# A change to a kernel

A Trainium2 kernel in raw Bass. Each change is traced through the code before it is run; then its result is given, and at the end why.

## The inputs

From the reference program:

~~~python
D_MODEL = 1024
BATCH = 1
SEQ = 256
DEPTH = 2
CONV_WIDTH = D_MODEL // 2
CONV_GROUPS = 8
CONV_KERNEL = 31
N_HEADS = 8
HEAD_DIM = 64
N_KV_HEADS = 2
GQA = N_HEADS // N_KV_HEADS
ATTN_WIDTH = N_HEADS * HEAD_DIM
KV_WIDTH = N_KV_HEADS * HEAD_DIM
MIX_WIDTH = CONV_WIDTH + ATTN_WIDTH
N_BRANCH = 3
IN_WIDTH = 2 * CONV_WIDTH + ATTN_WIDTH + 6 * KV_WIDTH + N_HEADS * N_BRANCH
CMP_BLOCK = 32
CMP_STRIDE = 16
CMP_HIDDEN = 256
SEL_BLOCK = 64
SEL_TOPK = 8
WINDOW = 512
Q_BLOCK = 128
FORCE_BONUS = 1e4
NEG_INF = -1e30
D_FF = 2816
N_EXPERTS = 8
TOP_K = 2
D_FF_EXPERT = 3584
N_DENSE = (DEPTH + 1) // 2
N_MOE = DEPTH // 2
EPS = 1e-6
kernel_name = "hymba_conformer_nsa_moe_block"
_drawn_inputs = setup_inputs
def setup_inputs(seed: int = 0) -> dict:
    key = jax.random.key(seed)
    ks = jax.random.split(key, 32)
    def nrm(k, shape, scale):
        return jax.random.normal(k, shape, jnp.float32) * scale
    L, Dh = DEPTH, HEAD_DIM
    return {
        "x": nrm(ks[0], (BATCH, SEQ, D_MODEL), 1.0),
        "attn_norm_g": 1.0 + nrm(ks[1], (L, D_MODEL), 0.02),
        "w_in": nrm(ks[2], (L, D_MODEL, IN_WIDTH), D_MODEL ** -0.5),
        "conv_dw_w": nrm(ks[3], (L, CONV_KERNEL, CONV_WIDTH), CONV_KERNEL ** -0.5),
        "conv_dw_b": nrm(ks[4], (L, CONV_WIDTH), 0.02),
        "conv_ln_g": 1.0 + nrm(ks[5], (L, CONV_WIDTH), 0.02),
        "conv_ln_b": nrm(ks[6], (L, CONV_WIDTH), 0.02),
        "q_norm_g": 1.0 + nrm(ks[7], (L, Dh), 0.02),
        "k_norm_g": 1.0 + nrm(ks[8], (L, N_BRANCH, Dh), 0.02),
        "cmp_pos_k": nrm(ks[9], (L, CMP_BLOCK, Dh), 0.1),
        "cmp_pos_v": nrm(ks[10], (L, CMP_BLOCK, Dh), 0.1),
        "cmp_k_w1": nrm(ks[11], (L, CMP_BLOCK * Dh, CMP_HIDDEN), (CMP_BLOCK * Dh) ** -0.5),
        "cmp_k_b1": nrm(ks[12], (L, CMP_HIDDEN), 0.02),
        "cmp_k_w2": nrm(ks[13], (L, CMP_HIDDEN, Dh), CMP_HIDDEN ** -0.5),
        "cmp_k_b2": nrm(ks[14], (L, Dh), 0.02),
        "cmp_v_w1": nrm(ks[15], (L, CMP_BLOCK * Dh, CMP_HIDDEN), (CMP_BLOCK * Dh) ** -0.5),
        "cmp_v_b1": nrm(ks[16], (L, CMP_HIDDEN), 0.02),
        "cmp_v_w2": nrm(ks[17], (L, CMP_HIDDEN, Dh), CMP_HIDDEN ** -0.5),
        "cmp_v_b2": nrm(ks[18], (L, Dh), 0.02),
        "w_out": nrm(ks[19], (L, MIX_WIDTH, D_MODEL), MIX_WIDTH ** -0.5),
        "ffn_norm_g": 1.0 + nrm(ks[20], (L, D_MODEL), 0.02),
        "dense_w1": nrm(ks[21], (N_DENSE, D_MODEL, D_FF), D_MODEL ** -0.5),
        "dense_w3": nrm(ks[22], (N_DENSE, D_MODEL, D_FF), D_MODEL ** -0.5),
        "dense_w2": nrm(ks[23], (N_DENSE, D_FF, D_MODEL), D_FF ** -0.5),
        "router_w": nrm(ks[24], (N_MOE, D_MODEL, N_EXPERTS), D_MODEL ** -0.5),
        "moe_w1": nrm(ks[25], (N_MOE, N_EXPERTS, D_MODEL, D_FF_EXPERT), D_MODEL ** -0.5),
        "moe_w3": nrm(ks[26], (N_MOE, N_EXPERTS, D_MODEL, D_FF_EXPERT), D_MODEL ** -0.5),
        "moe_w2": nrm(ks[27], (N_MOE, N_EXPERTS, D_FF_EXPERT, D_MODEL), D_FF_EXPERT ** -0.5),
    }
def setup_inputs(seed=0):
    import zlib
    import numpy as np
    out = dict(_drawn_inputs(seed))
    spreads = {}
    factors = {'q_norm_g': 2.689,
     'k_norm_g': 4.149,
     'cmp_pos_k': 3.113,
     'cmp_k_b1': 8.0,
     'cmp_k_b2': 6.557,
     'cmp_v_b1': 2.822,
     'cmp_v_b2': 3.737}
    for name, (base, spread) in spreads.items():
        noise = np.random.default_rng([zlib.crc32(name.encode()), seed]).standard_normal(out[name].shape)
        drawn = base * np.exp(spread * noise) if base else spread * noise
        out[name] = __import__('jax').numpy.asarray(drawn.astype(out[name].dtype))
    for name, factor in factors.items():
        out[name] = (out[name] * factor).astype(out[name].dtype)
    return out
~~~

## The kernel

This version passes the check below. Parts that the changes do not touch are left out, as marked.

~~~python
from contextlib import ExitStack
import concourse.bass as bass
from concourse import mybir
P = 128
BANK = 512
ALU = mybir.AluOpType
ACT = mybir.ActivationFunctionType
F32 = mybir.dt.float32
F32R = mybir.dt.float32r
I32 = mybir.dt.int32
AX_X = mybir.AxisListType.X
NEG = -1e30
EPS = 1e-6
def hymba_trunk(nc, x, w_in, cmp_k_w1, cmp_v_w1, w_out, dense_w1, dense_w3, dense_w2,
                moe_w1, moe_w3, moe_w2, small, rows, router, out):
    S, D = x.shape
    L = w_in.shape[0]
    CONV = w_out.shape[1] // 2
    HD, KV, G = 64, 2, 4
# ... lines 20 to 22 left out
    NCMP = (S - CMP_BLOCK) // CMP_STRIDE + 1
    CPAD = 32
    MC = CPAD + NCMP
    HID = cmp_k_w1.shape[2]
    FD = dense_w1.shape[1]
    E, FE = moe_w1.shape[0], moe_w1.shape[2]
    NT = S // P
    KD = D // P
    NH = D // BANK
# ... lines 32 to 37 left out
    FCH = FE // BANK
    FB = BANK // P
# ... lines 40 to 42 left out
    col, at = {}, 0
# ... lines 44 to 48 left out
    SLOTS, SLOT, PIECE, RAW, SPLIT = 4, 8 * BANK, 4 * BANK, 7, 3
    DG = 2 * P
    NDG = FD // DG
# ... lines 52 to 63 left out
    slot_of = {key: n for n, key in enumerate(slots)}
    halved = [key for key in slots if key[0] == "win" and key[2] < 2]
    turn_of = {key: len([o for o in slots[:n + 1] if o not in halved and slot_of[o] % SLOTS == n % SLOTS])
               for n, key in enumerate(slots)}
# ... lines 68 to 75 stand in the diff
    MIXED = (((0, 0, P, 0),), ((1, 0, HALF, 0), (2, 0, HALF, HALF)))
    PAIRED = (((0, 0, HALF, 0), (1, 0, HALF, HALF)),)
    WHOLE = (((0, 0, P, 0),), ((0, P, P, 0),))
# ... lines 79 to 97 stand in the diff
        if lead == 0:
            return order
        own = [key for key in order if key[3] == 0 and key[0] != "e2"]
        got, ahead, met = own[:2 * lead], own[2 * lead:], 0
        for key in order:
# ... lines 103 to 111 left out
    FETCH = [fetches(lanes, LEAD if t == 0 else 0) for t, lanes in enumerate(LANES)]
    FETCH_AGAIN = fetches(WHOLE, 0)
    PART = [{key: m for m, key in enumerate(order)} for order in FETCH]
    PART_AGAIN = {key: m for m, key in enumerate(FETCH_AGAIN)}
    def tally(each_turn, again):
        at = [0]
        for n in each_turn:
            at.append(at[-1] + n)
        return at, again
    PARTS = tally([len(order) for order in FETCH], len(FETCH_AGAIN))
    USES = tally([len(uses(lanes)) for lanes in LANES], len(uses(WHOLE)))
# ... lines 123 to 130 stand in the diff
        for t, lanes in enumerate(LANES):
            last = last_uses(lanes)
            for what in FETCH[t]:
# ... lines 134 to 142 left out
    PLACE, FILLED = places()
    ctx = ExitStack()
    with ctx:
        def sb(name, shape, dt=F32):
            return ctx.enter_context(nc.sbuf_tensor(name, shape, dt))
        def sem(name):
            return ctx.enter_context(nc.semaphore(name))
        ring = sb("ring", [P, SLOTS * SLOT])
        SHIFT = 16
        assert SHIFT * 4 == 64
        scratch_phase = ExitStack()
        scratch = scratch_phase.enter_context(nc.sbuf_tensor("scratch", [P, 2 * SPLIT * PIECE + 2 * SHIFT], F32))
# ... lines 155 to 162 left out
        ident = sb("ident", [P, P])
        before = sb("before", [P, P])
# ... lines 165 to 188 left out
        wgt_tab = sb("wgt_tab", [P, NT, 2 * E])
# ... lines 190 to 202 left out
        def carve(sizes):
            at, got = 0, []
# ... lines 205 to 221 left out
        def spare(part, n, end):
            at = taken[part]
# ... lines 224 to 241 left out
        hn_flat = hn[:].rearrange("p i d -> p (i d)")
# ... lines 243 to 252 left out
        def sb_d(name, shape, dt=F32):
            return dense_phase.enter_context(nc.sbuf_tensor(name, shape, dt))
        hT_hi, hT_lo = sb_d("hT_hi", [P, KD, S], F32R), sb_d("hT_lo", [P, KD, S], F32R)
        dact_hi, dact_lo = sb_d("dact_hi", [P, 2, 2, S], F32R), sb_d("dact_lo", [P, 2, 2, S], F32R)
        dsg, dact = sb_d("dsg", [P, 2, 2 * S]), sb_d("dact", [P, 2, 2 * S])
        dense_phase.close()
# ... lines 259 to 265 stand in the diff
        slot_weight = sb_e("slot_weight", [P, 2])
        key, rank, room, extra = sb_e("key", [P, E]), sb_e("rank", [P, E]), sb_e("room", [P, E]), sb_e("extra", [P, E])
        above, perm = sb_e("above", [P, E, E]), sb_e("perm", [P, E, E])
        moved = sb_e("moved", [P, NT, E, E])
# ... lines 270 to 277 stand in the diff
        glu_arrived = [sem(f"glu{h}_arrived") for h in range(2)]
        slot_arrived = [sem(f"slot{s}_arrived") for s in range(SLOTS)]
        piece_arrived = [sem(f"piece{s}_arrived") for s in range(RAW)]
        part_arrived = [sem(f"part{s}_arrived") for s in range(RING)]
# ... lines 282 to 305 left out
        o_psum, mix_ready = sem("o_psum"), sem("mix_ready")
# ... lines 307 to 311 left out
        w_hi_ready, w_lo_ready, w_used = sem("w_hi_ready"), sem("w_lo_ready"), sem("w_used")
# ... lines 313 to 315 left out
        dve_step, act_step = sem("dve_step"), sem("act_step")
        logit_psum, lse_ready, lexp_ready, chosen_ready, pos_psum, trips_ready, eidx_ready, tie_ready = (
            sem("logit_psum"), sem("lse_ready"), sem("lexp_ready"), sem("chosen_ready"), sem("pos_psum"),
            sem("trips_ready"), sem("eidx_ready"), sem("tie_ready"))
        order_ready, iota_ready = sem("order_ready"), sem("iota_ready")
        hback_psum, h_ready = sem("hback_psum"), sem("h_ready")
        sg_ready, act_ready = sem("sg_ready"), sem("act_ready")
# ... lines 323 to 330 stand in the diff
        def place(t):
            return (t + 2) % RAW
        def raw(t):
            return ring[:, place(t) * PIECE:(place(t) + 1) * PIECE]
# ... lines 335 to 350 left out
        def split_part(low, t):
            at = (low * SPLIT + t % SPLIT) * PIECE + SHIFT
# ... lines 353 to 355 left out
        def last_read(key):
            kind, l, c = key
            if kind[0] == "d":
                return w_lo_ready, piece_of[key] + 1
            return {"win": (glu_psum, CC * (l + 1)) if c < 2 else (z_psum, 6 * l + Z_COUNT[c - 2][1]),
                    "cmp": (hid_psum, l + 1),
                    "wout": (wo_psum, 2 * NT * l + NH * (NT - 1) + c + 1)}[kind]
        def wait_slot(eng, kind, l, c):
            n = slot_of[kind, l, c]
            eng.wait_ge(slot_arrived[n % SLOTS], 16 * turn_of[kind, l, c])
# ... lines 366 to 389 stand in the diff
            return slice(n * P + tile[3], n * P + tile[3] + tile[2])
        units = [(0, 0, 0, 4), (0, 1, 0, 4), (1, 0, 0, 2), (1, 0, 2, 2), (1, 1, 0, 2), (1, 1, 2, 2)]
# ... lines 392 to 398 left out
        GLU_BANK = (0, 6, 7, 5)
        Z_COUNT, Z_BANK = ((5, 6), (1, 2), (3, 4)), ((0, 5), (2, 1), (4, 3))
        MEAN_BANK, VAR_BANK, DEV_BANK = (0, 1), (4, 6), (3, 1)
        ZDUP_BANK, HID_BANK, KC_BANK, CS_BANK = (6, 7), 2, 6, 7
        Q_BANK, K_BANK, CPT_BANK, O_BANK = (4, 0), (1, 3), (4, 6), (3, 0)
        Q_TURN, K_TURN, CONV_COUNT = (2, 4), (1, 3), (94, 124)
        S_BANK = ((7, 5), (4, 2), (1, 3), (6, 5), (2, 0), (1, 7))
        PT_BANK = ((0, 7), (4, 5), (4, 6), (5, 6), (5, 6), (0, 7))
# ... lines 407 to 414 stand in the diff
        def _(sp):
            for i in range(NT):
                sp.dma_start(x_sb[:, i, :], x[i * P:(i + 1) * P, :]).then_inc(x_loaded[i], 16)
            tenant = {}
            for key in stream:
                if key in slot_of:
                    n = slot_of[key]
                    parts, dst, arrived = (2 * (n % SLOTS), 2 * (n % SLOTS) + 1), slot(n), slot_arrived[n % SLOTS]
                else:
                    t = piece_of[key]
                    parts, dst, arrived = (place(t),), raw(t), piece_arrived[t % RAW]
                for before_it in dict.fromkeys(tenant[q] for q in parts if q in tenant):
                    sp.wait_ge(*last_read(before_it))
                tenant.update({q: key for q in parts})
                src, k, m = source(*key)
                dst = dst[:, 0:k * m].rearrange("p (k n) -> p k n", k=k)
                if key in halved:
                    sp.dma_start(dst[:, :, 0:S], src[:, :, 0:S]).then_inc(glu_arrived[0], 16)
                    if key[2] == 1:
                        for c in range(2):
                            sp.dma_start(view("win", key[1], c)[:, :, S:BANK],
                                         source("win", key[1], c)[0][:, :, S:BANK]).then_inc(glu_arrived[1], 16)
                else:
                    sp.dma_start(dst, src).then_inc(arrived, 16)
# ... lines 439 to 452 stand in the diff
                for m, (kind, c, half, who) in enumerate(FETCH[t], PARTS[0][t]):
                    s, _, after = PLACE[m]
                    if after is not None:
# ... lines 456 to 463 stand in the diff
                        else:
                            sp.wait_ge(order_ready, 1)
                            r = RANKS[t][who]
                            w[who] = weights(sp.value_load(order_i[0:1, r:r + 1], min_val=0, max_val=E - 1))
                    fetch(w[who], s, kind, c, half)
            sp.wait_ge(trips_ready, 1)
            more = sp.value_load(trips_i[0:1, 0:1], min_val=0, max_val=1)
            with sp.If(more > 0):
                freed = [last_uses(WHOLE)[key] for key in FETCH_AGAIN]
                sp.wait_ge(w_used, BASE + USES[0][TURNS])
# ... lines 474 to 484 stand in the diff
                sp.wait_ge(added, FOUR[0][TURNS - 1] + q + 1)
                sp.dma_start(out[i * P:(i + 1) * P, n * BANK:(n + 1) * BANK],
                             x_sb[:, i, n * BANK:(n + 1) * BANK]).then_inc(stored, 16)
            sp.wait_ge(stored, 16 * NT * NH)
        @block.gpsimd
        def _(pl):
            nc.gpsimd.memset(ident[:], 0.0).then_inc(const_step, 1)
# ... lines 492 to 507 left out
            nc.gpsimd.memset(tie[:, 0:1], float(16 * S * E)).then_inc(tie_ready, 1)
# ... lines 509 to 526 left out
            for l in range(L):
# ... lines 528 to 532 left out
                def squares(h):
                    pl.wait_ge(centred_ready, 2 * l + h + 1)
                    part = slice(2 * h, 2 * h + 2)
# ... lines 536 to 582 left out
        def _(sc):
# ... lines 584 to 608 left out
            for l in range(L):
# ... lines 610 to 785 left out
                if l == 0:
                    for g in range(NDG + 1):
                        if g >= 1:
                            sc.wait_ge(dact_ready, g)
                            if g >= 3:
                                sc.wait_ge(w_used, piece_of["d2", 0, g - 3] + 1)
# ... lines 792 to 794 left out
                        if g < NDG:
                            sc.wait_ge(w_used, piece_of["d1", 0, g] + 1)
                            if g >= 2:
                                sc.wait_ge(dact_ready, g - 1)
                            nc.scalar.activation(dsg[:, g % 2, :], bank[4 + g % 2][:], ACT.Silu).then_inc(dsg_ready, 1)
# ... lines 800 to 802 left out
            for q in range(4):
                i, h = divmod(q, 2)
                sc.wait_ge(hback_psum, q + 1)
                nc.scalar.copy(h_rows[:, i, h * BANK:(h + 1) * BANK], bank[HBACK_BANK[q]][:]).then_inc(h_ready, 1)
            sc.wait_ge(lse_ready, 1)
            nc.scalar.activation(rv[:, 3, :], rv[:, 2, :], ACT.Exp).then_inc(lexp_ready, 1)
            nc.scalar.activation(cstat[:, 1:2], ones[:, 0:1], ACT.Silu)
            def gathered(j, lanes, q):
                sc.wait_ge(xs_psum, nth(j, FOUR, q + 1))
                width = len(lanes) * P
# ... lines 813 to 851 stand in the diff
                turn(t, LANES[t], LANES[t + 1] if t + 1 < TURNS else None)
            sc.wait_ge(trips_ready, 1)
# ... lines 854 to 861 left out
        def _(dv):
# ... lines 863 to 872 left out
            def mean_square(m, i):
                dv.wait_ge(ss_ready, NH * (NT * m + i + 1))
                V.tensor_scalar(ss[:, i:i + 1], half_ms[:, i, 0:1], half_ms[:, i, 1:2], EPS, ALU.add,
                                ALU.add).then_inc(ms_ready, 1)
# ... lines 877 to 907 left out
            def add_to_x(b, i, n):
                part = x_sb[:, i, n * BANK:(n + 1) * BANK]
# ... lines 910 to 1265 left out
            def select_again(j):
                dv.wait_ge(own_psum, nth(j, OWN, 0))
# ... lines 1268 to 1287 left out
                                        op1=ALU.subtract))
            link(V.tensor_reduce(mcount[:, 0:1], order_f[:], AX_X, ALU.max))
            link(V.tensor_scalar(mcount[:, 0:1], mcount[:, 0:1], 0.0, None, ALU.is_gt))
# ... lines 1291 to 1329 stand in the diff
            pe.wait_ge(const_ready, 7)
            def keep_busy(b, n):
                for _ in range(n):
# ... lines 1333 to 1346 left out
            for l in range(L):
# ... lines 1348 to 1355 left out
                def z_product(c, i):
# ... lines 1357 to 1359 left out
                    dst = bank[Z_BANK[c][i]][:, 0:w.shape[2]]
# ... lines 1361 to 1371 left out
                def glu_product(c):
# ... lines 1373 to 1376 left out
                    if c in glu_hi:
                        for half in range(2):
                            pe.wait_ge(glu_lo_ready, 4 * l + 2 * (c - 1) + half + 1)
                            dst, hi, lo = bank[GLU_BANK[c]][:, half * S:(half + 1) * S], glu_hi[c][:, half], glu_lo[c][:, half]
# ... lines 1381 to 1670 left out
                if l == 0:
                    keep_busy(3, 20)
                    pe.wait_ge(hTs_ready, 3)
                    def up(kind, g):
                        t = piece_of[kind, 0, g]
                        pe.wait_ge(w_lo_ready, t + 1)
                        if g >= 2:
                            pe.wait_ge(dact_ready, g - 1)
                        hi, lo = split_views(t, KD)
                        for f in range(2):
                            dst = bank[(4 if kind == "d1" else 6) + g % 2][:, f * S:(f + 1) * S]
                            c = slice(f * P, (f + 1) * P)
                            for k in range(KD):
                                if k == KD // 2:
                                    pe.wait_ge(hTs_ready, 4)
                                T.matmul(dst, hi[:, k, c], hT_hi[:, k, :], start=(k == 0), stop=False)
                                T.matmul(dst, hi[:, k, c], hT_lo[:, k, :], start=False, stop=False)
                                last = T.matmul(dst, lo[:, k, c], hT_hi[:, k, :], start=False, stop=(k == KD - 1))
                        last.then_inc(w_used, 1)
                    def down(g):
                        t = piece_of["d2", 0, g]
                        pe.wait_ge(w_lo_ready, t + 1)
                        pe.wait_ge(dact_lo_ready, g + 1)
                        hi, lo = split_views(t, 2)
                        order = [(f, n, i) for f in range(2) for n in range(NH) for i in range(NT)]
                        if g == NDG - 1:
                            order.sort(key=lambda o: o[2])
                        for f, n, i in order:
                            first, end = g == 0 and f == 0, g == NDG - 1 and f == 1
                            c = slice(n * BANK, (n + 1) * BANK)
                            dst, r = bank[2 * n + i][:], slice(i * P, (i + 1) * P)
                            T.matmul(dst, dact_hi[:, g % 2, f, r], hi[:, f, c], start=first, stop=False)
                            T.matmul(dst, dact_hi[:, g % 2, f, r], lo[:, f, c], start=False, stop=False)
                            last = T.matmul(dst, dact_lo[:, g % 2, f, r], hi[:, f, c], start=False, stop=end)
                            if end and (n, i) == (NH - 1, 0):
                                last.then_inc(dense_done, 1)
                        last.then_inc(w_used, 1)
# ... lines 1708 to 1720 left out
            def gather(lanes, q):
                width = len(lanes) * P
                for k in range(2):
                    kk = 2 * q + k
                    for i in range(NT):
                        last = T.matmul(bank[XS_BANK[q]][:, k * S:k * S + width], h_rows[:, i, kk * P:(kk + 1) * P],
                                        sel[:, i, 0:width], start=(i == 0), stop=(i == NT - 1))
# ... lines 1728 to 1858 stand in the diff
    from concourse import mybir as mb
    from concourse.bass_utils import run_bass_kernel_spmd
    a = {name: np.asarray(v) for name, v in inputs.items()}
    B, S, D = a["x"].shape
    L, P = a["w_in"].shape[0], 128
    HD, KV, G = 64, 2, 4
    def cols(v):
# ... lines 1866 to 1882 left out
    half = wo.shape[1] // 2
# ... lines 1884 to 1899 left out
~~~

## The check

Each version is built for the chip and then run in the instruction-level simulator with its race detector on. The run must end, and the outputs must be finite and agree with the reference within bounds. A version can fail by a data race, a semaphore race, a deadlock, NaN or inf, wrong values, a read of memory that it has not written, or a refusal by the build. The simulator fills memory that was never written with NaN and refuses most reads of bytes that still belong to an earlier tile.

## Change 1, to the kernel above

~~~diff
--- before.py
+++ after.py
@@ -68,8 +68,12 @@
     piece_of = {key: n for n, key in enumerate(pieces)}
     BASE = len(pieces)
     assert E == 8 and BASE % SPLIT == 0
-    RING = 14
-    FIRST_PARTS = (4, 5, 6, 7, 8, 9, 10, 11, 12, 13, 0, 1, 2, 3)
+    RING, EXTRA, RING_AGAIN = 16, 2, 14
+    FIRST_PARTS = (4, 5, 6, 7, 8, 9, 10, 11, 12, 13, 0, 1, 2, 3, 14, 15)
+    SUBS = (2, 2, 2, 1)
+    BLOCKS = len(SUBS)
+    CHUNK = tuple(sum(SUBS[:c]) for c in range(BLOCKS))
+    assert sum(SUBS) == FCH
     HALF, QUARTER = P // 2, P // 4
     SHARED = tuple(((2, n * QUARTER, QUARTER, 0), (n, HALF, QUARTER, QUARTER), (n, 0, QUARTER, HALF),
                     (n, QUARTER, QUARTER, HALF + QUARTER)) for n in range(2))
@@ -79,19 +83,26 @@
     RANKS = ((0, 2, 3), (1, 4, 5), (6, 7))
     LANES = (SHARED, MIXED, PAIRED)
     TURNS = len(LANES)
-    LEAD = 4
+    LEAD = 5
     def readers(lane):
         return tuple(dict.fromkeys(tile[0] for tile in lane))
     def uses(lanes):
         order = []
-        for c in range(FCH + 1):
-            if c < FCH:
-                order += [("e1", c, half, x, n) for n in range(len(lanes)) for half in range(2) for x in readers(lanes[n])]
+        def up(kind, c, n):
+            order.extend((kind, c, part, x, n) for part in range(2 * SUBS[c]) for x in readers(lanes[n]))
+        def down(c, n):
+            order.extend(("e2", c, part, x, n) for part in range(2 * SUBS[c]) for x in readers(lanes[n]))
+        for c in range(BLOCKS):
             for n in range(len(lanes)):
-                if c < FCH:
-                    order += [("e3", c, half, x, n) for half in range(2) for x in readers(lanes[n])]
-                if c >= 1:
-                    order += [("e2", c - 1, half, x, n) for half in range(2) for x in readers(lanes[n])]
+                up("e1", c, n)
+                if c >= 1 and n == len(lanes) - 1 and n > 0:
+                    down(c - 1, 0)
+            for n in range(len(lanes)):
+                up("e3", c, n)
+                if c >= 1 and n == len(lanes) - 1:
+                    down(c - 1, n)
+        for n in range(len(lanes)):
+            down(BLOCKS - 1, n)
         return order
     def fetches(lanes, lead):
         order = list(dict.fromkeys(key[:4] for key in uses(lanes)))
@@ -123,8 +134,8 @@
     STEPS = tally([FCH * len(lanes) for lanes in LANES], FCH * len(WHOLE))
     OWN, FOUR = tally([len(lanes) for lanes in LANES], len(WHOLE)), tally([4] * TURNS, 4)
     COPIED = tally([2 * len(lanes) for lanes in LANES], 2 * len(WHOLE))
+    SUMS = tally([2 * BLOCKS * len(lanes) for lanes in LANES], 2 * BLOCKS * len(WHOLE))
     SELECTS = tally([NT * sum(len(readers(lane)) for lane in lanes) for lanes in LANES], NT * len(WHOLE))
-    assert PARTS[1] % RING == 0
     def places():
         free, got, filled = list(FIRST_PARTS), [], [0] * RING
         until = {}
@@ -259,7 +270,9 @@
         def sb_e(name, shape, dt=F32):
             return expert_phase.enter_context(nc.sbuf_tensor(name, shape, dt))
         h_rows = sb_e("h_rows", [P, NT, D])
-        actT = sb_e("actT", [P, 2, BANK])
+        actT = sb_e("actT", [P, 2, 2 * BANK])
+        act = sb_e("act", [P, 2, 2 * BANK])
+        ring_more = sb_e("ring_more", [P, EXTRA * PIECE])
         ye = sb_e("ye", [P, 2, D])
         sel = sb_e("sel", [P, NT, 2 * P])
         selT = sb_e("selT", [P, 2, S])
@@ -270,8 +283,7 @@
         order_f, order_i = sb_e("order_f", [P, E]), sb_e("order_i", [P, E], I32)
         iota_x = sb_e("iota_x", [P, QUARTER + HALF])
         xs = hT
-        sg = hn_flat[:, 0:2 * BANK].rearrange("p (a n) -> p a n", a=2)
-        act = hn_flat[:, 2 * BANK:4 * BANK].rearrange("p (a n) -> p a n", a=2)
+        sg = hn_flat[:, 0:4 * BANK].rearrange("p (a n) -> p a n", a=2)
         expert_phase.close()
         bank = [ctx.enter_context(nc.psum_tensor(f"bank{b}", [P, BANK], F32)) for b in range(8)]
         x_loaded, par_loaded = [sem(f"x{i}_loaded") for i in range(NT)], sem("par_loaded")
@@ -323,8 +335,7 @@
         actT_psum, actT_ready = sem("actT_psum"), sem("actT_ready")
         sel_ready, own_psum, own_ready = sem("sel_ready"), sem("own_psum"), sem("own_ready")
         xs_psum, xs_ready = sem("xs_psum"), sem("xs_ready")
-        ye_left_ready, ye_right_ready, back_psum, added = (
-            sem("ye_left_ready"), sem("ye_right_ready"), sem("back_psum"), sem("added"))
+        down_psum, summed, back_psum, added = sem("down_psum"), sem("summed"), sem("back_psum"), sem("added")
         dense_done, stored = sem("dense_done"), sem("stored")
         def slot(n):
             return ring[:, (n % SLOTS) * SLOT:(n % SLOTS + 1) * SLOT]
@@ -366,24 +377,37 @@
         def wait_raw(eng, t):
             eng.wait_ge(piece_arrived[t % RAW], 16 * (t // RAW + 1))
         def part(s):
-            home, at = (ring, s) if s < 2 * SLOTS else (scratch, s - 2 * SLOTS)
+            if s < 2 * SLOTS:
+                home, at = ring, s
+            elif s < 2 * SLOTS + 2 * SPLIT:
+                home, at = scratch, s - 2 * SLOTS
+            else:
+                home, at = ring_more, s - 2 * SLOTS - 2 * SPLIT
             return home[:, at * PIECE:(at + 1) * PIECE]
         def nth(j, counts, n):
             at, again = counts
             return at[j] + n if isinstance(j, int) else j * again + (at[TURNS] + n)
         def used(j, lanes, key):
             return nth(j, USES, BASE + uses(lanes).index(key) + 1)
-        def step(lanes, c, n):
-            return c * len(lanes) + n
+        def step(lanes, c, n, sub=0):
+            return CHUNK[c] * len(lanes) + n * SUBS[c] + sub
+        def sums(lanes, c, n):
+            return 2 * (c * len(lanes) + n)
+        def up_pair(lanes, kind, c, n):
+            return UP_PAIR[((2 * c + (kind == "e3")) * len(lanes) + n) % 3]
+        def turn_bank(lanes, c, n, sub):
+            return DOWN_BANK[sub if c < BLOCKS - 1 else n]
+        def last_part(c):
+            return 2 * SUBS[c] - 1
         def part_place(j, key):
-            return PLACE[PARTS[0][j] + PART[j][key]][0] if isinstance(j, int) else PART_AGAIN[key] % RING
+            return PLACE[PARTS[0][j] + PART[j][key]][0] if isinstance(j, int) else PART_AGAIN[key] % RING_AGAIN
         def wait_part(eng, j, key):
             if isinstance(j, int):
                 s, turn, _ = PLACE[PARTS[0][j] + PART[j][key]]
                 eng.wait_ge(part_arrived[s], 16 * turn)
             else:
-                turn, s = divmod(PART_AGAIN[key], RING)
-                eng.wait_ge(part_arrived[s], j * (16 * (PARTS[1] // RING)) + 16 * (FILLED[s] + turn + 1))
+                turn, s = divmod(PART_AGAIN[key], RING_AGAIN)
+                eng.wait_ge(part_arrived[s], j * (16 * (PARTS[1] // RING_AGAIN)) + 16 * (FILLED[s] + turn + 1))
         def rows_of(tile):
             return slice(tile[3], tile[3] + tile[2])
         def slots_of(n, tile):
@@ -407,8 +431,7 @@
         WO_BANK = ((4, 3), (2, 5))
         TR_BANK = ((4, 5, 6, 7), (0, 6, 7, 1))
         LN0 = 24
-        UP_BANK, T_BANK, Y_BANK, XS_BANK = (0, 1, 2), 3, ((4, 5), (6, 7)), (1, 2, 0, 1)
-        BACK_BANK, LAST_BACK_BANK = (4, 5, 6, 7), (6, 7, 0, 1)
+        UP_PAIR, DOWN_BANK, XS_BANK, BACK_BANK = ((0, 1), (2, 3), (4, 5)), (6, 7), (2, 3, 4, 5), (6, 7, 4, 5)
         HBACK_BANK, POS_BANK, COUNT0 = (3, 4, 6, 5), 1, 32
         block = ctx.enter_context(nc.Block())
         @block.sync
@@ -439,14 +462,16 @@
             def weights(e):
                 return (moe_w1[e].rearrange("(k p) n -> p k n", p=P), moe_w3[e].rearrange("(k p) n -> p k n", p=P),
                         moe_w2[e].rearrange("(k p) n -> p k n", p=P))
-            def fetch(w, s, kind, c, half):
+            def fetch(w, s, kind, c, at):
                 w1, w3, w2 = w
                 if kind == "e2":
-                    src = w2[:, c * FB + 2 * half:c * FB + 2 * half + 2, :]
+                    f = CHUNK[c] * FB + 2 * at
+                    src = w2[:, f:f + 2, :]
                     dst = part(s).rearrange("p (k n) -> p k n", k=2)
                 else:
-                    src = (w1 if kind == "e1" else w3)[:, 4 * half:4 * half + 4, c * BANK:(c + 1) * BANK]
-                    dst = part(s).rearrange("p (k n) -> p k n", k=4)
+                    k, n = 4 // SUBS[c], SUBS[c] * BANK
+                    src = (w1 if kind == "e1" else w3)[:, k * at:k * at + k, CHUNK[c] * BANK:CHUNK[c] * BANK + n]
+                    dst = part(s).rearrange("p (k n) -> p k n", k=k)
                 sp.dma_start(dst, src).then_inc(part_arrived[s], 16)
             for t in range(TURNS):
                 w = {}
@@ -456,8 +481,10 @@
                         sp.wait_ge(w_used, BASE + after)
                     elif s in tenant:
                         sp.wait_ge(*last_read(tenant[s]))
+                    elif s < 2 * SLOTS + 2 * SPLIT:
+                        sp.wait_ge(o_psum, NT * L)
                     else:
-                        sp.wait_ge(o_psum, NT * L)
+                        sp.wait_ge(*last_read(("wout", L - 1, NH - 1)))
                     if who not in w:
                         if RANKS[t][who] == 0:
                             w[who] = weights(0)
@@ -474,11 +501,11 @@
                 with sp.Fori(0, E) as j:
                     w = weights(j)
                     for m, (kind, c, half, _) in enumerate(FETCH_AGAIN):
-                        if m >= RING:
-                            sp.wait_ge(w_used, nth(j, USES, BASE + freed[m - RING]))
+                        if m >= RING_AGAIN:
+                            sp.wait_ge(w_used, nth(j, USES, BASE + freed[m - RING_AGAIN]))
                         else:
-                            sp.wait_ge(w_used, nth(j, USES, BASE + freed[m - RING] - USES[1]))
-                        fetch(w, m % RING, kind, c, half)
+                            sp.wait_ge(w_used, nth(j, USES, BASE + freed[m - RING_AGAIN] - USES[1]))
+                        fetch(w, m % RING_AGAIN, kind, c, half)
                 sp.wait_ge(added, FOUR[0][TURNS] + E * FOUR[1])
             for q in range(NT * NH):
                 n, i = divmod(q, NT)
@@ -813,39 +840,38 @@
                 nc.scalar.copy(xs[:, 2 * q:2 * q + 2, 0:width],
                                bank[XS_BANK[q]][:].rearrange("p (k s) -> p k s", k=2)[:, :, 0:width]).then_inc(xs_ready, 1)
             def silu(j, lanes, c, n):
-                sc.wait_ge(w_used, used(j, lanes, ("e1", c, 1, readers(lanes[n])[-1], n)))
+                sc.wait_ge(w_used, used(j, lanes, ("e1", c, last_part(c), readers(lanes[n])[-1], n)))
                 if c >= 1:
-                    sc.wait_ge(act_ready, nth(j, STEPS, step(lanes, c - 1, n) + 1))
-                b = UP_BANK[(2 * c * len(lanes) + n) % 3]
-                nc.scalar.activation(sg[:, n, :], bank[b][:], ACT.Silu).then_inc(sg_ready, 1)
+                    sc.wait_ge(act_ready, nth(j, STEPS, step(lanes, c - 1, n, SUBS[c - 1] - 1) + 1))
+                for sub in range(SUBS[c]):
+                    nc.scalar.activation(sg[:, n, sub * BANK:(sub + 1) * BANK], bank[up_pair(lanes, "e1", c, n)[sub]][:],
+                                         ACT.Silu).then_inc(sg_ready, 1)
             def turned(j, lanes, c, n):
-                sc.wait_ge(actT_psum, nth(j, STEPS, step(lanes, c, n) + 1))
-                nc.scalar.copy(actT[:, n, :], bank[T_BANK][:]).then_inc(actT_ready, 1)
+                for sub in range(SUBS[c]):
+                    sc.wait_ge(actT_psum, nth(j, STEPS, step(lanes, c, n, sub) + 1))
+                    b = turn_bank(lanes, c, n, sub)
+                    nc.scalar.copy(actT[:, n, sub * BANK:(sub + 1) * BANK], bank[b][:]).then_inc(actT_ready, 1)
             def own_slots(j, n):
                 sc.wait_ge(own_psum, nth(j, OWN, n + 1))
-                nc.scalar.copy(selT[:, n, :], bank[T_BANK][:, 0:S]).then_inc(own_ready, 1)
-                nc.scalar.copy(slot_weight[:, n:n + 1], bank[T_BANK][:, S:S + 1]).then_inc(own_ready, 1)
-            def left_half(j, lanes, n):
-                sc.wait_ge(w_used, used(j, lanes, ("e2", FCH - 1, 1, readers(lanes[n])[-1], n)))
-                nc.scalar.activation(ye[:, n, 0:BANK], bank[Y_BANK[n][0]][:], ACT.Copy,
-                                     scale=slot_weight[:, n:n + 1]).then_inc(ye_left_ready, 1)
+                nc.scalar.copy(selT[:, n, :], bank[DOWN_BANK[n]][:, 0:S]).then_inc(own_ready, 1)
+                nc.scalar.copy(slot_weight[:, n:n + 1], bank[DOWN_BANK[n]][:, S:S + 1]).then_inc(own_ready, 1)
             def turn(j, lanes, following=None):
-                for c in range(FCH):
-                    for n in range(len(lanes)):
+                for c in range(BLOCKS):
+                    silu(j, lanes, c, 0)
+                    if c >= 1:
+                        turned(j, lanes, c - 1, 0)
+                    for n in range(1, len(lanes)):
                         silu(j, lanes, c, n)
                         if c >= 1:
                             turned(j, lanes, c - 1, n)
-                    if 2 <= c < 2 + len(lanes):
-                        own_slots(j, c - 2)
+                    if c == 0:
+                        for n in range(len(lanes)):
+                            own_slots(j, n)
                 if following is not None:
-                    gathered(j + 1, following, 0)
-                    gathered(j + 1, following, 1)
+                    for q in range(4):
+                        gathered(j + 1, following, q)
                 for n in range(len(lanes)):
-                    turned(j, lanes, FCH - 1, n)
-                    if following is not None:
-                        gathered(j + 1, following, 2 + n)
-                for n in range(len(lanes)):
-                    left_half(j, lanes, n)
+                    turned(j, lanes, BLOCKS - 1, n)
             for q in range(4):
                 gathered(0, LANES[0], q)
             for t in range(TURNS):
@@ -1291,39 +1317,53 @@
             V.tensor_copy(trips_i[:], mcount[:, 0:1]).then_inc(trips_ready, 1)
             dv.wait_ge(trips_ready, 1)
             def gated(j, lanes, c, n):
-                dv.wait_ge(sg_ready, nth(j, STEPS, step(lanes, c, n) + 1))
-                dv.wait_ge(w_used, used(j, lanes, ("e3", c, 1, readers(lanes[n])[-1], n)))
-                b = UP_BANK[((2 * c + 1) * len(lanes) + n) % 3]
-                V.tensor_tensor(act[:, n, :], sg[:, n, :], bank[b][:], ALU.mult).then_inc(act_ready, 1)
-            def right_half(j, lanes, n):
-                dv.wait_ge(own_ready, nth(j, COPIED, 2 * (n + 1)))
-                dv.wait_ge(w_used, used(j, lanes, ("e2", FCH - 1, 1, readers(lanes[n])[-1], n)))
-                V.tensor_scalar(ye[:, n, BANK:], bank[Y_BANK[n][1]][:], slot_weight[:, n:n + 1], None,
-                                ALU.mult).then_inc(ye_right_ready, 1)
-            def add_back(j, banks):
-                for q, b in enumerate(banks):
+                dv.wait_ge(w_used, used(j, lanes, ("e3", c, last_part(c), readers(lanes[n])[-1], n)))
+                for sub in range(SUBS[c]):
+                    dv.wait_ge(sg_ready, nth(j, STEPS, step(lanes, c, n, sub) + 1))
+                    cols = slice(sub * BANK, (sub + 1) * BANK)
+                    V.tensor_tensor(act[:, n, cols], sg[:, n, cols], bank[up_pair(lanes, "e3", c, n)[sub]][:],
+                                    ALU.mult).then_inc(act_ready, 1)
+            def summing(j, lanes, c, n):
+                dv.wait_ge(w_used, used(j, lanes, ("e2", c, last_part(c), readers(lanes[n])[-1], n)))
+                if c == 0:
+                    dv.wait_ge(own_ready, nth(j, COPIED, 2 * (n + 1)))
+                for h in range(NH):
+                    cols = slice(h * BANK, (h + 1) * BANK)
+                    if c == 0:
+                        V.tensor_scalar(ye[:, n, cols], bank[DOWN_BANK[h]][:], slot_weight[:, n:n + 1], None,
+                                        ALU.mult).then_inc(summed, 1)
+                    else:
+                        dv.wait_ge(summed, nth(j, SUMS, sums(lanes, c - 1, n) + h + 1))
+                        V.scalar_tensor_tensor(out=ye[:, n, cols], in0=bank[DOWN_BANK[h]][:], scalar=slot_weight[:, n:n + 1],
+                                               in1=ye[:, n, cols], op0=ALU.mult, op1=ALU.add).then_inc(summed, 1)
+            def add_back(j):
+                for q, b in enumerate(BACK_BANK):
                     n, i = divmod(q, NT)
                     dv.wait_ge(back_psum, nth(j, FOUR, q + 1))
                     add_to_x(b, i, n).then_inc(added, 1)
             def turn(j, lanes, following=None):
-                for c in range(FCH):
+                for c in range(BLOCKS):
                     if c == 0 and isinstance(j, int) and j > 0:
-                        add_back(j - 1, BACK_BANK)
+                        add_back(j - 1)
+                    if c >= 1 and len(lanes) > 1:
+                        summing(j, lanes, c - 1, 0)
                     for n in range(len(lanes)):
                         gated(j, lanes, c, n)
-                    if c == 4 and following is not None:
+                    if c >= 1:
+                        summing(j, lanes, c - 1, len(lanes) - 1)
+                    if c == 1 and following is not None:
                         select(following)
                 for n in range(len(lanes)):
-                    right_half(j, lanes, n)
+                    summing(j, lanes, BLOCKS - 1, n)
             for t in range(TURNS):
                 turn(t, LANES[t], t + 1 if t + 1 < TURNS else None)
-            add_back(TURNS - 1, LAST_BACK_BANK)
+            add_back(TURNS - 1)
             more = dv.value_load(trips_i[0:1, 0:1], min_val=0, max_val=1)
             with dv.If(more > 0):
                 with dv.Fori(0, E) as j:
                     select_again(j)
                     turn(j, WHOLE)
-                    add_back(j, BACK_BANK)
+                    add_back(j)
         @block.tensor
         def _(pe):
             T = nc.tensor
@@ -1728,131 +1768,135 @@
                 last.then_inc(xs_psum, 1)
             def piece(j, key):
                 return part(part_place(j, key)).rearrange("p (k n) -> p k n", k=2 if key[0] == "e2" else 4)
-            def arrived(j, lanes, n, kind, c, half):
+            def arrived(j, lanes, n, kind, c, at):
                 w = {}
                 for x in readers(lanes[n]):
                     if x not in [y for lane in lanes[:n] for y in readers(lane)]:
-                        wait_part(pe, j, (kind, c, half, x))
-                    w[x] = piece(j, (kind, c, half, x))
+                        wait_part(pe, j, (kind, c, at, x))
+                    k = 2 if kind == "e2" else 4 // SUBS[c]
+                    w[x] = part(part_place(j, (kind, c, at, x))).rearrange("p (k n) -> p k n", k=k)
                 return w
             def last_tiles(lane):
                 return [max(t for t, tile in enumerate(lane) if tile[0] == x) for x in readers(lane)]
             def up(j, lanes, kind, c, n):
                 number = (2 * c + (kind == "e3")) * len(lanes) + n
-                b = UP_BANK[number % 3]
                 if number >= 3:
                     (c0, third), n0 = divmod((number - 3) // len(lanes), 2), (number - 3) % len(lanes)
-                    pe.wait_ge(act_ready if third else sg_ready, nth(j, STEPS, step(lanes, c0, n0) + 1))
-                for half in range(2):
+                    pe.wait_ge(act_ready if third else sg_ready, nth(j, STEPS, step(lanes, c0, n0, SUBS[c0] - 1) + 1))
+                subs, ks = SUBS[c], 4 // SUBS[c]
+                for at in range(2 * subs):
                     if number == 0:
-                        pe.wait_ge(xs_ready, nth(j, FOUR, 3 + half))
-                    w = arrived(j, lanes, n, kind, c, half)
-                    for k in range(4):
-                        kk = 4 * half + k
-                        for t, tile in enumerate(lanes[n]):
-                            mm = T.matmul(bank[b][rows_of(tile), :], xs[:, kk, slots_of(n, tile)], w[tile[0]][:, k, :],
-                                          start=(kk == 0), stop=(kk == KD - 1))
-                            if k == 3 and t in last_tiles(lanes[n]):
-                                mm.then_inc(w_used, 1)
+                        pe.wait_ge(xs_ready, nth(j, FOUR, 3 if ks * at < KD // 2 else 4))
+                    w = arrived(j, lanes, n, kind, c, at)
+                    for k in range(ks):
+                        kk = ks * at + k
+                        for sub in range(subs):
+                            dst = bank[up_pair(lanes, kind, c, n)[sub]]
+                            for t, tile in enumerate(lanes[n]):
+                                mm = T.matmul(dst[rows_of(tile), :], xs[:, kk, slots_of(n, tile)],
+                                              w[tile[0]][:, k, sub * BANK:(sub + 1) * BANK],
+                                              start=(kk == 0), stop=(kk == KD - 1))
+                                if k == ks - 1 and sub == subs - 1 and t in last_tiles(lanes[n]):
+                                    mm.then_inc(w_used, 1)
             def transposes(j, lanes, c, n):
-                pe.wait_ge(act_ready, nth(j, STEPS, step(lanes, c, n) + 1))
-                if step(lanes, c, n) > 0:
-                    pe.wait_ge(actT_ready, nth(j, STEPS, step(lanes, c, n)))
-                if n == 0 and 2 <= c < 2 + len(lanes):
-                    pe.wait_ge(own_ready, nth(j, COPIED, 2 * (c - 1)))
-                for k in range(FB):
-                    last = T.transpose(bank[T_BANK][:, k * P:(k + 1) * P], act[:, n, k * P:(k + 1) * P], ident[:])
-                last.then_inc(actT_psum, 1)
+                if c == 0 and n == 0:
+                    pe.wait_ge(own_ready, nth(j, COPIED, 2 * len(lanes)))
+                elif c < BLOCKS - 1 or n == 0:
+                    before_it = sums(lanes, c, n)
+                    pe.wait_ge(summed, nth(j, SUMS, before_it))
+                for sub in range(SUBS[c]):
+                    pe.wait_ge(act_ready, nth(j, STEPS, step(lanes, c, n, sub) + 1))
+                    for k in range(FB):
+                        f = slice((sub * FB + k) * P, (sub * FB + k + 1) * P)
+                        last = T.transpose(bank[turn_bank(lanes, c, n, sub)][:, k * P:(k + 1) * P], act[:, n, f], ident[:])
+                    last.then_inc(actT_psum, 1)
             def down(j, lanes, c, n):
-                pe.wait_ge(actT_ready, nth(j, STEPS, step(lanes, c, n) + 1))
-                if c == 0 and n == 0 and not (isinstance(j, int) and j == 0):
-                    pe.wait_ge(added, nth(j, FOUR, 0))
-                for half in range(2):
-                    w = arrived(j, lanes, n, "e2", c, half)
+                pe.wait_ge(actT_ready, nth(j, STEPS, step(lanes, c, n if c < BLOCKS - 1 else len(lanes) - 1, SUBS[c] - 1) + 1))
+                if c == BLOCKS - 1 and n > 0:
+                    pe.wait_ge(summed, nth(j, SUMS, sums(lanes, c, n)))
+                parts = 2 * SUBS[c]
+                for at in range(parts):
+                    w = arrived(j, lanes, n, "e2", c, at)
                     for k in range(2):
-                        f0 = (2 * half + k) * P
-                        start, end = c == 0 and half == 0 and k == 0, c == FCH - 1 and half == 1 and k == 1
+                        f0 = (2 * at + k) * P
+                        start, end = at == 0 and k == 0, at == parts - 1 and k == 1
                         for h in range(NH):
                             for t, tile in enumerate(lanes[n]):
-                                mm = T.matmul(bank[Y_BANK[n][h]][rows_of(tile), :],
+                                mm = T.matmul(bank[DOWN_BANK[h]][rows_of(tile), :],
                                               actT[:, n, f0 + tile[3]:f0 + tile[3] + tile[2]],
                                               w[tile[0]][:, k, h * BANK:(h + 1) * BANK], start=start, stop=end)
                                 if k == 1 and h == NH - 1 and t in last_tiles(lanes[n]):
                                     mm.then_inc(w_used, 1)
             def own_slots(j, lanes, n, columns):
-                pe.wait_ge(actT_ready, nth(j, STEPS, step(lanes, 1, len(lanes) - 1) + 1 + n * len(lanes)))
+                b = DOWN_BANK[n]
                 for i in range(NT):
-                    T.transpose(bank[T_BANK][:, i * P:(i + 1) * P], sel[:, i, n * P:(n + 1) * P], ident[:])
+                    T.transpose(bank[b][:, i * P:(i + 1) * P], sel[:, i, n * P:(n + 1) * P], ident[:])
                 for i in range(NT):
                     for tile in lanes[n]:
-                        last = T.matmul(bank[T_BANK][rows_of(tile), S:S + 1], sel[:, i, slots_of(n, tile)],
+                        last = T.matmul(bank[b][rows_of(tile), S:S + 1], sel[:, i, slots_of(n, tile)],
                                         wgt_tab[:, i, bass.ds(columns[tile[0]], 1)], start=(i == 0), stop=(i == NT - 1))
                 last.then_inc(own_psum, 1)
-            def scatter(j, lanes, banks):
-                pe.wait_ge(ye_left_ready, nth(j, OWN, len(lanes)))
-                if banks is not LAST_BACK_BANK:
-                    pe.wait_ge(ye_right_ready, nth(j, OWN, len(lanes)))
-                for q, b in enumerate(banks):
+            def scatter(j, lanes):
+                pe.wait_ge(summed, nth(j, SUMS, 2 * BLOCKS * len(lanes)))
+                for q, b in enumerate(BACK_BANK):
                     h, i = divmod(q, NT)
-                    if q == NT and banks is LAST_BACK_BANK:
-                        pe.wait_ge(ye_right_ready, nth(j, OWN, len(lanes)))
                     for n in range(len(lanes)):
                         last = T.matmul(bank[b][:], selT[:, n, i * P:(i + 1) * P], ye[:, n, h * BANK:(h + 1) * BANK],
                                         start=(n == 0), stop=(n == len(lanes) - 1))
                     last.then_inc(back_psum, 1)
             def turn(j, lanes, columns, previous=None, following=None):
-                for c in range(FCH):
-                    for n in range(len(lanes)):
-                        up(j, lanes, "e1", c, n)
+                for c in range(BLOCKS):
+                    up(j, lanes, "e1", c, 0)
+                    if c == 0 and previous is not None:
+                        scatter(j - 1, previous)
+                    if c >= 1:
+                        transposes(j, lanes, c - 1, 0)
+                    if len(lanes) > 1:
+                        up(j, lanes, "e1", c, 1)
                         if c >= 1:
-                            transposes(j, lanes, c - 1, n)
-                    if c == 0 and previous is not None:
-                        scatter(j - 1, previous, BACK_BANK)
-                    for n in range(len(lanes)):
-                        up(j, lanes, "e3", c, n)
-                        if c == FCH - 1 and n == len(lanes) - 1 and following is not None:
-                            pe.wait_ge(sel_ready, SELECTS[0][j + 2])
-                            pe.wait_ge(sg_ready, STEPS[0][j + 1])
-                            gather(following, 0)
-                            pe.wait_ge(act_ready, STEPS[0][j + 1] - 1)
-                            gather(following, 1)
+                            down(j, lanes, c - 1, 0)
+                    if c == 0 and not (isinstance(j, int) and j == 0):
+                        pe.wait_ge(added, nth(j, FOUR, 0))
+                    up(j, lanes, "e3", c, 0)
+                    if c == 0:
+                        own_slots(j, lanes, 0, columns)
+                    if len(lanes) > 1:
                         if c >= 1:
-                            down(j, lanes, c - 1, n)
-                        if n == 0 and 2 <= c < 2 + len(lanes):
-                            own_slots(j, lanes, c - 2, columns)
-                transposes(j, lanes, FCH - 1, 0)
+                            transposes(j, lanes, c - 1, 1)
+                        up(j, lanes, "e3", c, 1)
+                        if c == 0:
+                            own_slots(j, lanes, 1, columns)
+                    if c >= 1:
+                        down(j, lanes, c - 1, len(lanes) - 1)
                 if following is not None:
-                    pe.wait_ge(act_ready, STEPS[0][j + 1])
+                    pe.wait_ge(sel_ready, SELECTS[0][j + 2])
+                    pe.wait_ge(sg_ready, STEPS[0][j + 1])
+                    gather(following, 0)
+                    gather(following, 1)
+                    pe.wait_ge(act_ready, STEPS[0][j + 1] - 1)
                     gather(following, 2)
-                for n in range(1, len(lanes)):
-                    transposes(j, lanes, FCH - 1, n)
-                down(j, lanes, FCH - 1, 0)
-                if following is not None:
-                    pe.wait_ge(xs_ready, nth(j + 1, FOUR, 1))
                     gather(following, 3)
-                for n in range(1, len(lanes)):
-                    down(j, lanes, FCH - 1, n)
+                for n in range(len(lanes)):
+                    transposes(j, lanes, BLOCKS - 1, n)
+                for n in range(len(lanes)):
+                    down(j, lanes, BLOCKS - 1, n)
             keep_busy(2, 3)
             pe.wait_ge(sel_ready, SELECTS[0][1])
             pe.wait_ge(h_ready, 4)
             for q in range(4):
-                if q == 3:
-                    pe.wait_ge(xs_ready, 1)
                 gather(LANES[0], q)
             for t in range(TURNS):
                 turn(t, LANES[t], RANKS[t], LANES[t - 1] if t > 0 else None, LANES[t + 1] if t + 1 < TURNS else None)
-            scatter(TURNS - 1, LANES[TURNS - 1], LAST_BACK_BANK)
+            scatter(TURNS - 1, LANES[TURNS - 1])
             pe.wait_ge(trips_ready, 1)
             more = pe.value_load(trips_i[0:1, 0:1], min_val=0, max_val=1)
             with pe.If(more > 0):
                 with pe.Fori(0, E) as j:
                     pe.wait_ge(sel_ready, nth(j, SELECTS, SELECTS[1]))
                     for q in range(4):
-                        if q == 3:
-                            pe.wait_ge(xs_ready, nth(j, FOUR, 1))
                         gather(WHOLE, q)
                     turn(j, WHOLE, (j + E,))
-                    scatter(j, WHOLE, BACK_BANK)
+                    scatter(j, WHOLE)
 def kernel(**inputs):
     import numpy as np
     import concourse.bacc as bacc
~~~

### Trace

1. Hunks in order.
 - `RING` 14→16, `EXTRA`, `RING_AGAIN = 14`, `FIRST_PARTS`, `SUBS = (2,2,2,1)`, `CHUNK`. `LEAD` 4→5. `uses()` gets a new order.
 - `SUMS` is added and the assert on `PARTS[1]` goes.
 - `actT` doubles, `act` and `ring_more` become expert tiles, and `sg` takes all of `hn_flat`.
 - `down_psum` and `summed` replace the two `ye_*_ready` semaphores.
 - `part`, `step`, `sums`, `up_pair`, `turn_bank` and the bank tables change.
 - SP: fetch shapes, the first wait for places 14 and 15, and the `RING_AGAIN` loop.
 - ACT: `silu`, `turned`, `own_slots`, order of `turn`. DVE: `gated`, `summing`, `add_back`.
 - PE: `up`, `transposes`, `down`, `own_slots`, `scatter`, `gather` order.

2. Shapes. `CHUNK = (0,2,4,6)` and the sum is 7 = FCH. An e1 part with two subs has k=2, n=1024, 2048 elements = PIECE. `at` 0..3 covers k 0..7. Block 3 has k=4, n=512, `at` 0..1. An e2 part starts at `CHUNK[c]*4 + 2*at`, so block 2 covers rows-of-128 16..23 and block 3 covers 24..27, of 28. `sg` takes 4*512 = 2048 = hn's 2*1024.

3. Does the PE issue match `uses()`? For two lanes the list per block is e1 n0, e1 n1, down(c-1,0), e3 n0, e3 n1, down(c-1,1). PE issues the same products. For one lane both give e1, e3, down. Each part increments `w_used` once per reader: in `up` at `k == ks-1 and sub == subs-1`, in `down` at `k == 1 and h == NH-1`. Reader order and last-tile order agree in SHARED: (2, n), tiles 0 and 3. Counts match.

4. Up pairs. `number` 0,1,2 use (0,1),(2,3),(4,5). Number 6 (e3 c1 n0) waits number 3 (e3 c0 n1) through `act_ready` at step(0,1,1)+1 = 4. Number 7 waits number 4 (e1 c1 n0) through `sg_ready` step(1,0,1)+1 = 6. Number 14 waits number 11, `act_ready` 12. Each count includes the last sub, so both banks of the pair are released.

5. Banks 6 and 7 carry own slots, transposes and down sums. Could transposes overwrite an unread sum? T(0,0) waits `own_ready` for 2*len copies. T(0,1) waits `summed` 2, both halves of sum(0,0). T(1,0) waits 4. T(3,0) waits 12, everything before block 3. T(3,1) goes to bank 7, already free. down(3,0) waits the copy of both lanes, down(3,1) waits `summed` 14. Every overwrite has its wait.

6. Turn boundary. `scatter(j-1)` writes 6,7,4,5 after up number 0, which waited `xs_ready` 4, so banks 4,5 are read out; 6,7 are covered by `summed` 8*len. Number 2 writes (4,5) after `pe.wait_ge(added, nth(j, FOUR, 0))`. Own slots in 6,7 also follow it. Number 1 on (2,3) precedes that wait, but scatter never uses those. With one lane the wait precedes number 1 as well.

7. Gather for the next turn into 2,3,4,5. Block 3 numbers 12..15 use banks 0,2,4,0. The `sg_ready` wait for all 14 frees bank 2; bank 3 belonged to number 10, whose reader number 13 waited for. `act_ready` 13 frees bank 4, and number 11, already waited for by 14, frees bank 5. xs is overwritten only after `xs_psum`, issued behind the last up; MATMULs complete in program order by the Trainium skill's TensorE page.

8. SBUF reuse. `gated(c,n)` waits e3 c n, issued after T(c-1,n), so `act` is free. `silu` waits the last sub of block c-1 in `act_ready`. T(c,n) follows down(c-1,n), so `actT` is free. `ye` in block 0 is written after a down that follows the previous scatter. The read-modify-write of `ye` waits `summed` at sums(c-1,n)+h+1, on the same engine, which the DVE needs: the Trainium skill's VectorE page says its drain does not make read-after-write safe. `scalar_tensor_tensor` has one PSUM tensor input, legal by the PSUM page. Cross-turn `slot_weight` and `selT` writes follow `own_psum`, behind the previous scatter.

9. Circular waits. At block 1 DVE starts with sum(0,0), needing down(0,0), which needs T(0,0), own slots and e1 c1 n1. That up waits number 2, done by gated(0,0) earlier. ACT's own-slot waits follow both silus of block 0, so number 3's wait on number 0 passes. In block 3, gated(3,0) needs sum(2,0), whose down precedes e3. With one lane, T(c-1,0) waits sum(c-2,0), which DVE issues one iteration earlier. No cycle appears.

10. Places 14 and 15. `ring_more` lies, if tiles stack in order, 24 to 40 KiB past the phase base, over `dsg` and `dact` of the dense phase and whatever lies beyond. Its first fill waits the last `wout` product, `wo_psum` 4+2+1+1 = 8, in layer 1. Layer 0's dense work is long past. Attention buffers beyond are not printed, but the final projection likely comes after their last reads. The total space cannot be formed.

11. Does the ring of 16 suffice in turn 0? Ten expert-0 parts go first. If ten stayed ahead throughout, e3 c1 part 3 of reader 2 would need 10 + 4 (e2) + 4 (e3) = 18 places, more than 16, and SP would wait on a later use. How `met` and `ahead` pace the lead stands in left-out lines 103 to 111, and `places()` is also cut. A lead that shrinks to five needs 13. The printed lines do not decide it; without the lead, retention is 8 plus streaming, which fits.

12. The overflow loop has 42 parts, 42 % 14 = 0, and places 0..13 restart from `FILLED`. Fetch 14 (e2 c0 part 2) waits key 0; fetch 28 (e3 c2) waits key 14 (e2 c0), freed at block 1's end. Fetches 38,39 wait keys 24,25, freed in block 2. The next gather into 4,5 is behind `sel_ready`, which DVE raises after `add_back`. Counts hold.

13. `own_slots` in DVE's `select` moved to block 1, after `own_psum` work in block 0 on PE. Its inner waits are not printed; the matching `select_again` waits `own_psum`.

14. Forecast: the printed waits close the bank and buffer reuse. The riskiest new access is the block transposes into banks 6 and 7, closed by `pe.wait_ge(summed, nth(j, SUMS, before_it))`. The residual risks are the unseen pacing of the lead (a deadlock) and the unseen space total.

Verdict before the run: it passes the check (chance of passing: 69 in 100).

### Result

The version failed with a data race.

~~~text
RaceCondition: Single-core race (core 0)
READ(wgt_tab) without proper synchronization with prior op WRITE(wgt_tab) which is DVE instruction #606, but this READ is only synchronized with DVE instructions through #597.
Prior Instruction I-4148 : DVE TensorReduce wait:S[dve_step]>=81 out=[dt.float32@wgt_tab_set:[[32, 128], [16, 2], [1, 8]]] in=[dt.float32@moved_set:[[128, 128], [8, 16], [1, 8]]] op=AluOpType.add axis=AxisListType.X  update:S[dve_step]++1
Current Instruction I-7658 :  PE Matmult out=[dt.float32@bank6_set+256:[[512, 32], [1, 1]]] in=[dt.float32@wgt_tab_set+3:[[32, 128], [1, 1]], dt.float32@sel_set:[[512, 128], [1, 32]]] start_tensor_calc=True stop_tensor_calc=False tile_size=(128, 32) tile_position=(0, 0) 
~~~

## Trying a fix

The message names two accesses to `wgt_tab`: the write is DVE instruction #606, a TensorReduce from `moved`; the read is PE's matmul into bank6, ordered only behind DVE #597. The bank and `wgt_tab+3` fit `own_slots` of turn 0, lane 0. The change moved those slots into block 0 and dropped their wait on `actT_ready`, which had implied `act_ready` and so DVE's work before the turns. Now PE has only `sel_ready`, `h_ready` and `xs_ready`, none raised late enough. A repair must order the weight matmuls behind the table. `trips_ready` is raised by DVE's last instruction before its turns, likely after every write to `wgt_tab`. Waiting on `act_ready` would also need `gated`. Placed inside `own_slots`, the wait covers both lanes and `WHOLE`.

~~~diff
--- before.py
+++ after.py
@@ -1832,4 +1832,5 @@
                 for i in range(NT):
                     T.transpose(bank[b][:, i * P:(i + 1) * P], sel[:, i, n * P:(n + 1) * P], ident[:])
+                pe.wait_ge(trips_ready, 1)
                 for i in range(NT):
                     for tile in lanes[n]:
~~~

DVE raises `trips_ready` once, before its first `gated`, so PE's matmuls then follow #606. A cycle would need DVE's tail to wait on a product issued after the own slots, and no printed line does so. The semaphore never falls, so later turns and the loop pass at once. What remains is a fault hidden behind this one: the moved `select`, the pacing of the lead, or the new tiles over older buffers. These keep the estimate moderate. Chance of passing: 77 in 100.

The patched version passed the check.

The pass confirms that the reported race is gone and that the check finds no other fault behind it; the patched version was not run on a chip. The patch cures the fault and keeps the early `own_slots`, though its weight matmuls also wait for DVE's trailing work up to `trips_ready`. "PE has only `sel_ready`, `h_ready` and `xs_ready`" is false: `wait_part` adds arrivals, and SP fetches ranked experts' parts after `order_ready`. That `trips_ready` follows every `wgt_tab` write was guessed at left-out lines.

## Why change 1 failed

The Trainium skill's architecture page gives the rule: engines run in parallel and are ordered only through semaphores. Before the change, the copy behind `actT_ready` followed transposes that wait for `act_ready`, which DVE first raises in its turns, after `trips_ready`. In turn 0, block 0 nothing replaces that chain: up numbers 0, 1 and 2 skip the `number >= 3` wait, and the `added` wait is skipped for `j == 0`. A chip has no such order either: if PE arrived early it would read unfinished weights. Whether its timing ever does so was not tested.

The trace in hindsight. No step visited the `wgt_tab` read. Step 5 followed the moved `own_slots` only as a user of banks 6 and 7: "T(0,0) waits `own_ready` for 2*len copies". That protects the bank after the read and says nothing about the operands before it.

Step 1 listed the PE `own_slots` hunk without noting that its line `pe.wait_ge(actT_ready, ...)` was removed, and no later step asked what that wait carried.

Step 6 said "Own slots in 6,7 also follow it" of the `added` wait. That holds at the turn boundary the step treats, but not in turn 0, and no step asked what orders `own_slots` there.

Step 13 looked at DVE's `select` and not at the PE consumer. Its wording "`own_slots` in DVE's `select` moved to block 1" is also wrong: the diff moves `select(following)` on DVE to c == 1, while `own_slots` belongs to PE and ACT and moves to c == 0.

Listing PE's waits from `pe.wait_ge(sel_ready, SELECTS[0][1])` to the first block-0 `own_slots` would have shown no wait on `act_ready` or `trips_ready`. The part arrivals reach DVE's routing work through `order_ready`, on which SP waits before ranked fetches, or through `w_used` increments that stand behind PE's own `sel_ready` wait. Step 14 then named bank reuse as the riskiest access, and its residual risks, the pacing of the lead and the space total, left out the order of the operands that the moved block reads.

To carry over. When a change moves a block earlier or drops a wait in front of it, list every operand the block reads on its first trip and find a remaining wait, direct or through other engines, that covers each operand's last writer, remembering that some waits are skipped for `j == 0` or small counts.
